# A change to a kernel

A Trainium2 kernel in Tile. Each change is traced through the code before it is run; then its result is given, and at the end why.

## The inputs

From the reference program:

~~~python
D_MODEL = 1024
BATCH = 1
SEQ = 512
DEPTH = 2
SSM_WIDTH = D_MODEL
MLSTM_WIDTH = D_MODEL
MIX_WIDTH = SSM_WIDTH + MLSTM_WIDTH
SSM_GROUP = 16
SSM_GROUPS = SSM_WIDTH // SSM_GROUP
SSM_STATE = 64
MLSTM_HEADS = 4
MLSTM_HEAD_DIM = MLSTM_WIDTH // MLSTM_HEADS
CONV_WIDTH = 4
MLSTM_CHUNK = 64
IN_COLS = 2 * SSM_WIDTH + 3 * MLSTM_WIDTH
EPS = 1e-6
kernel_name = "hybrid_s5_mlstm_parallel_heads"
_first_inputs = setup_inputs
_narrow_inputs = setup_inputs
~~~

The reference program's inputs, by name, type and shape:

~~~text
x: float32 [1, 512, 1024]
c: float32 [1, 1024]
norm_gain: float32 [2, 1024]
w_mod: float32 [2, 1024, 3072]
b_mod: float32 [2, 3072]
w_in: float32 [2, 1024, 5120]
ssm_lambda_re: float32 [2, 64, 64]
ssm_lambda_im: float32 [2, 64, 64]
ssm_log_dt: float32 [2, 64]
ssm_b_re: float32 [2, 64, 64, 16]
ssm_b_im: float32 [2, 64, 64, 16]
ssm_c_re: float32 [2, 64, 16, 64]
ssm_c_im: float32 [2, 64, 16, 64]
ssm_d: float32 [2, 1024]
ssm_w_glu: float32 [2, 1024, 1024]
ssm_b_glu: float32 [2, 1024]
ssm_out_gain: float32 [2, 1024]
m_conv_w: float32 [2, 4, 1024]
m_conv_b: float32 [2, 1024]
m_wq: float32 [2, 4, 256, 256]
m_wk: float32 [2, 4, 256, 256]
m_wv: float32 [2, 4, 256, 256]
m_w_gates: float32 [2, 3072, 8]
m_b_igate: float32 [2, 4]
m_b_fgate: float32 [2, 4]
m_norm_gain: float32 [2, 1024]
m_skip: float32 [2, 1024]
w_out: float32 [2, 2048, 1024]
final_gain: float32 [1024]
~~~

## The kernel

This version passes the check below. Parts that the changes do not touch are left out, as marked.

~~~python
import math
from contextlib import ExitStack
import concourse.bass as bass
import concourse.tile as tile
from concourse import mybir
from concourse._compat import with_exitstack
from concourse.masks import make_identity
F32 = mybir.dt.float32
F32R = mybir.dt.float32r
I32 = mybir.dt.int32
AF = mybir.ActivationFunctionType
ALU = mybir.AluOpType
PSUM = bass.MemoryType.PSUM
DRAM = bass.MemoryType.DRAM
P = 128
D = 1024
T = 512
KT = D // P
NL = 2
H = 4
DH = 256
G = 64
NS = 64
CG = 16
LCH = 8
NCH = T // LCH
EPS = 1e-6
_VEC = [("norm_gain", 8), ("b_mod", 24), ("b_glu", 8), ("out_gain", 8), ("conv_w", 32),
        ("conv_b", 8), ("m_gain", 8), ("skip", 8), ("final_gain", 8)]
VO = {}
_o = 0
for _n, _w in _VEC:
    VO[_n] = _o
    _o += _w
NV = _o
NM = 23
NW = 3
NY = 4
NSS = 11
@with_exitstack
def hybrid_trunk(ctx: ExitStack, tc: tile.TileContext, xT, c_col, vecs, w_mod, w_in, w_glu, w_out,
                 wqkv, wqkvT, wg, gb, s5p, s5b, s5c, s5d, outT, dbg=None):
    nc = tc.nc
    V, S, PE, GP, SY = nc.vector, nc.scalar, nc.tensor, nc.gpsimd, nc.sync
    const = ctx.enter_context(tc.tile_pool(name="const", bufs=1))
    mp = ctx.enter_context(tc.tile_pool(name="mp", bufs=NM))
    wp = ctx.enter_context(tc.tile_pool(name="wp", bufs=NW))
    yp = ctx.enter_context(tc.tile_pool(name="yp", bufs=NY))
    sp = ctx.enter_context(tc.tile_pool(name="sp", bufs=NSS))
    big = ctx.enter_context(tc.tile_pool(name="big", bufs=1))
    small = ctx.enter_context(tc.tile_pool(name="small", bufs=2))
    pp = ctx.enter_context(tc.tile_pool(name="pp", bufs=3, space=PSUM))
    pq = ctx.enter_context(tc.tile_pool(name="pq", bufs=4, space=PSUM))
    pg = ctx.enter_context(tc.tile_pool(name="pg", bufs=1, space=PSUM))
    dr = ctx.enter_context(tc.tile_pool(name="dr", bufs=1, space=DRAM))
    ctx.enter_context(tc.manual_schedule(engines={mybir.EngineType.SP, mybir.EngineType.PE}))
    ld = nc.sync.dma_start
    sto = nc.scalar.dma_start
    def mt(shape, dt=F32, name="m"):
        return mp.tile(shape, dt, tag="m", name=name)
    def wraw(shape, name):
        return wp.tile(shape, F32, tag="wr", name=name)
    def whl(shape, name):
        return (wp.tile(shape, F32R, tag="wh", name="wh_" + name),
                wp.tile(shape, F32R, tag="wl", name="wl_" + name))
    def sw_(shape, name):
        return sp.tile(shape, F32, tag="sw", bufs=3, name=name)
    def st_(shape, dt=F32, name="s"):
        return sp.tile(shape, dt, tag="s", name=name)
    def ptile(shape, name="q"):
        return pq.tile(shape, F32, tag="q", name=name)
    def r32(ap):
        return ap.bitcast(F32)
    def split(hi, lo, src, eng=None):
        S.activation(out=hi, in_=src, func=AF.Copy)
        (eng or V).tensor_tensor(out=lo, in0=src, in1=r32(hi), op=ALU.subtract)
    def rsqrt(out, x, shape):
        y = out
        V.tensor_scalar(out=y.bitcast(I32), in0=x.bitcast(I32), scalar1=-0.5,
                        scalar2=1597463007.0, op0=ALU.mult, op1=ALU.add)
        t = small.tile(shape, F32, tag="rs_t", name="rs_t")
        for _ in range(3):
            V.tensor_tensor(out=t, in0=y, in1=y, op=ALU.mult)
            V.scalar_tensor_tensor(out=t, in0=t, scalar=-0.5, in1=x, op0=ALU.mult, op1=ALU.mult)
            V.scalar_tensor_tensor(out=y, in0=t, scalar=1.5, in1=y, op0=ALU.add, op1=ALU.mult)
    ident = const.tile([P, P], F32, name="ident")
    make_identity(nc, ident)
    zeros = const.tile([P, T], F32, name="zeros")
    V.memset(zeros, 0.0)
    ones = const.tile([P, 2], F32, name="ones")
    V.memset(ones, 1.0)
    inv_d = const.tile([P, 1], F32, name="inv_d")
    V.memset(inv_d, 1.0 / D)
    sgn = const.tile([P, 1], F32, name="sgn")
    V.memset(sgn[0:64], -1.0)
    V.memset(sgn[64:128], 1.0)
    maskneg = const.tile([P, P], F32, name="maskneg")
    V.memset(maskneg, 0.0)
    GP.affine_select(out=maskneg, in_=maskneg, pattern=[[1, P]], base=0, channel_multiplier=-1,
                     compare_op=ALU.is_ge, fill=-1e30)
    onehot = const.tile([H, H, P], F32, name="onehot")
    V.tensor_copy(out=onehot, in_=ident[0:H, 0:H].unsqueeze(2).to_broadcast([H, H, P]))
    vec = const.tile([P, NL, NV], F32, name="vec")
    ld(out=vec, in_=vecs.rearrange("l p v -> p l v"))
    ccol = const.tile([P, KT], F32, name="ccol")
    ld(out=ccol, in_=c_col)
    gbt = const.tile([H, NL, 2], F32, name="gbt")
    ld(out=gbt, in_=gb.rearrange("l h t -> h l t"))
    spar = const.tile([P, NL, 3, G], F32, name="spar")
    ld(out=spar, in_=s5p.rearrange("l p t g -> p l t g"))
    def vcol(l, name, i):
        o = VO[name] + i
        return vec[:, l, o:o + 1]
    sc_t = const.tile([P, KT], F32, name="sc_t")
    S.activation(out=sc_t, in_=ccol, func=AF.Tanh, scale=0.5)
    silc = const.tile([P, KT], F32, name="silc")
    V.scalar_tensor_tensor(out=silc, in0=sc_t, scalar=1.0, in1=ccol, op0=ALU.add, op1=ALU.mult)
    V.tensor_scalar(out=silc, in0=silc, scalar1=0.5, scalar2=None, op0=ALU.mult)
    hb_glu = const.tile([P, NL, KT], F32, name="hb_glu")
    hskip = const.tile([P, NL, KT], F32, name="hskip")
    hgain = const.tile([P, NL, KT], F32, name="hgain")
    for dst, nm in ((hb_glu, "b_glu"), (hskip, "skip"), (hgain, "out_gain")):
        V.tensor_scalar(out=dst, in0=vec[:, :, VO[nm]:VO[nm] + KT], scalar1=0.5, scalar2=None,
                        op0=ALU.mult)
    Cp = [dr.tile([P, G, P], F32, name=f"Cp{l}") for l in range(NL)]
    K2 = [dr.tile([CG, G, 2 * LCH - 1, CG], F32, name=f"K2{l}") for l in range(NL)]
    Ud = [dr.tile([LCH, D, NCH], F32, name=f"Ud{l}") for l in range(NL)]
    Yd = [dr.tile([LCH, D, NCH], F32, name=f"Yd{l}") for l in range(NL)]
    Gd = [dr.tile([2, D, T], F32, name=f"Gd{l}") for l in range(NL)]
    X1 = dr.tile([D, T], F32, name="X1")
    a8r = const.tile([P, NL, 2, 32], F32, name="a8r")
    a8i = const.tile([P, NL, 2, 32], F32, name="a8i")
    def s5_params(l):
        cnt = [0]
        tmp = [mt([P, 16, G], name="part0"), st_([P, 8, G], name="part1")]
        def w_():
            cnt[0] += 1
            i = cnt[0] - 1
            return tmp[i // 16][:, i % 16]
        pw_ = mt([P, 2, G, 8], name="pw")
        tw = mt([P, 2, G, 8], name="tw")
        t0 = small.tile([P, 2, G], F32, tag="t0", name="t0")
        lre, lim, ldt = spar[:, l, 0], spar[:, l, 1], spar[:, l, 2]
        dt, mag, ph, n, sn, cs, ar, ai = (w_() for _ in range(8))
        S.activation(out=dt, in_=ldt, func=AF.Exp)
        V.tensor_tensor(out=mag, in0=lre, in1=dt, op=ALU.mult)
        S.activation(out=mag, in_=mag, func=AF.Exp)
        V.tensor_tensor(out=ph, in0=lim, in1=dt, op=ALU.mult)
        magic = 1.5 * 2.0 ** 23
        V.tensor_scalar(out=n, in0=ph, scalar1=1.0 / (2 * math.pi), scalar2=magic,
                        op0=ALU.mult, op1=ALU.add)
        V.tensor_scalar(out=n, in0=n, scalar1=magic, scalar2=None, op0=ALU.subtract)
# ... lines 153 to 157 left out
        V.tensor_scalar(out=ph, in0=ph, scalar1=0.5, scalar2=None, op0=ALU.mult)
        S.activation(out=cs, in_=ph, func=AF.Abs)
        V.tensor_scalar(out=cs, in0=cs, scalar1=-1.0, scalar2=math.pi / 2, op0=ALU.mult, op1=ALU.add)
        S.activation(out=sn, in_=ph, func=AF.Sin)
        S.activation(out=cs, in_=cs, func=AF.Sin)
        V.tensor_tensor(out=ai, in0=sn, in1=cs, op=ALU.mult)
        V.scalar_tensor_tensor(out=ai, in0=ai, scalar=2.0, in1=mag, op0=ALU.mult, op1=ALU.mult)
        V.tensor_tensor(out=sn, in0=sn, in1=sn, op=ALU.mult)
        V.tensor_scalar(out=sn, in0=sn, scalar1=-2.0, scalar2=1.0, op0=ALU.mult, op1=ALU.add)
        V.tensor_tensor(out=ar, in0=sn, in1=mag, op=ALU.mult)
# ... lines 168 to 170 left out
        V.tensor_copy(out=pr[:, :, 1], in_=ar)
        V.tensor_copy(out=pi[:, :, 1], in_=ai)
        u = st_([P, G, 8], name="pu")
        def cmul(orr, oi, xr, xi, yr, yi, uu):
            V.tensor_tensor(out=orr, in0=xr, in1=yr, op=ALU.mult)
            V.tensor_tensor(out=uu, in0=xi, in1=yi, op=ALU.mult)
            V.tensor_tensor(out=orr, in0=orr, in1=uu, op=ALU.subtract)
            V.tensor_tensor(out=oi, in0=xr, in1=yi, op=ALU.mult)
            V.tensor_tensor(out=uu, in0=xi, in1=yr, op=ALU.mult)
            V.tensor_tensor(out=oi, in0=oi, in1=uu, op=ALU.add)
# ... lines 181 to 196 left out
        V.tensor_tensor(out=den, in0=lre, in1=lre, op=ALU.mult)
        V.tensor_tensor(out=t, in0=lim, in1=lim, op=ALU.mult)
        V.tensor_tensor(out=den, in0=den, in1=t, op=ALU.add)
        V.reciprocal(out=den, in_=den)
        V.tensor_scalar(out=am, in0=ar, scalar1=-1.0, scalar2=None, op0=ALU.add)
        V.tensor_tensor(out=cr, in0=am, in1=lre, op=ALU.mult)
        V.tensor_tensor(out=t, in0=ai, in1=lim, op=ALU.mult)
        V.tensor_tensor(out=cr, in0=cr, in1=t, op=ALU.add)
        V.tensor_tensor(out=cr, in0=cr, in1=den, op=ALU.mult)
        V.tensor_tensor(out=ci, in0=ai, in1=lre, op=ALU.mult)
        V.tensor_tensor(out=t, in0=am, in1=lim, op=ALU.mult)
        V.tensor_tensor(out=ci, in0=ci, in1=t, op=ALU.subtract)
        V.tensor_tensor(out=ci, in0=ci, in1=den, op=ALU.mult)
        wr, wi = st_([P, G, 8], name="wr"), st_([P, G, 8], name="wi")
        def arrange(o1, o2, xr, xi):
            V.tensor_copy(out=o1[0:64], in_=xr[0:64])
            V.tensor_scalar(out=o1[64:128], in0=xi[64:128], scalar1=-1.0, scalar2=None, op0=ALU.mult)
            V.tensor_scalar(out=o2[0:64], in0=xi[0:64], scalar1=-1.0, scalar2=None, op0=ALU.mult)
            V.tensor_scalar(out=o2[64:128], in0=xr[64:128], scalar1=-1.0, scalar2=None, op0=ALU.mult)
# ... lines 216 to 218 left out
        shp = [P, G, 8]
        cmul(wr, wi, pr, pi, c1r.unsqueeze(2).to_broadcast(shp), c1i.unsqueeze(2).to_broadcast(shp), u)
        arrange(tw[:, 0], tw[:, 1], wr, wi)
        V.tensor_scalar(out=pi, in0=pi, scalar1=sgn, scalar2=None, op0=ALU.mult)
        return pw_, t0, tw
    def zero_k2(l):
        z = zeros[0:CG, 0:(LCH - 1) * CG]
        sto(out=K2[l][:, :, 0:LCH - 1, :].rearrange("c g k d -> c g (k d)"),
                     in_=z.unsqueeze(1).to_broadcast([CG, G, (LCH - 1) * CG]))
    GB = 8
    def s5_in_prep(l, pw_, t0, bws):
        kt = mt([P, G, CG], name="kt")
        for b in range(G // GB):
            gs = slice(b * GB, b * GB + GB)
            bt_in = st_([P, 2, GB, CG], name="bt_in")
            ld(out=bt_in, in_=s5b[l, :, :, gs, :])
            ct_in = st_([P, 2, GB, CG], name="ct_in")
            ld(out=ct_in, in_=s5c[l, :, :, gs, :])
            shp = [P, GB, LCH, CG]
            bt = mt(shp, name="bt")
            bu = mt(shp, name="bu")
            V.tensor_tensor(out=bt, in0=pw_[:, 0, gs, :].unsqueeze(3).to_broadcast(shp),
                            in1=bt_in[:, 0].unsqueeze(2).to_broadcast(shp), op=ALU.mult)
            V.tensor_tensor(out=bu, in0=pw_[:, 1, gs, :].unsqueeze(3).to_broadcast(shp),
                            in1=bt_in[:, 1].unsqueeze(2).to_broadcast(shp), op=ALU.mult)
            V.tensor_tensor(out=bt, in0=bt, in1=bu, op=ALU.add)
            c0 = small.tile([P, GB, CG], F32, tag="c0", name="c0")
            c0u = small.tile([P, GB, CG], F32, tag="c0u", name="c0u")
            shc = [P, GB, CG]
            V.tensor_tensor(out=c0, in0=t0[:, 0, gs].unsqueeze(2).to_broadcast(shc), in1=ct_in[:, 0], op=ALU.mult)
            V.tensor_tensor(out=c0u, in0=t0[:, 1, gs].unsqueeze(2).to_broadcast(shc), in1=ct_in[:, 1], op=ALU.mult)
            V.tensor_tensor(out=c0, in0=c0, in1=c0u, op=ALU.add)
            kps = ptile([P, GB, CG], "kps")
            for g in range(GB):
                PE.matmul(kps[:, g, :], lhsT=bt[:, g].rearrange("p k c -> p (k c)"),
                          rhs=c0[:, g, :], start=True, stop=True)
            S.activation(out=kt[:, gs, :], in_=kps, func=AF.Copy)
            bp = mt([P, GB, P], name="bp")
            for hf in range(2):
                tp = ptile([P, 4, P], "tp")
                for g in range(4):
                    PE.transpose(tp[:, g, :], bt[:, 4 * hf + g].rearrange("p k c -> p (k c)"), ident)
                S.activation(out=bp[:, 4 * hf:4 * hf + 4, :], in_=tp, func=AF.Copy)
            bws.append(bp)
            if b == G // GB - 1:
                dd = small.tile([CG, G], F32, tag="dd", name="dd")
                ld(out=dd, in_=s5d[l])
                ddg = mt([CG, G, CG], name="ddg")
                V.tensor_tensor(out=ddg, in0=dd.unsqueeze(2).to_broadcast([CG, G, CG]),
                                in1=ident[0:CG, 0:CG].unsqueeze(1).to_broadcast([CG, G, CG]), op=ALU.mult)
                V.tensor_tensor(out=kt[0:CG], in0=kt[0:CG], in1=ddg, op=ALU.add)
                for tau in range(LCH):
                    sto(out=K2[l][:, :, LCH - 1 + tau, :], in_=kt[tau * CG:(tau + 1) * CG])
            yield
    def s5_out_prep(l, tw):
        for b in range(G // GB):
            gs = slice(b * GB, b * GB + GB)
            ct_in = st_([P, 2, GB, CG], name="ct_in2")
            ld(out=ct_in, in_=s5c[l, :, :, gs, :])
            shp = [P, GB, LCH, CG]
            cw = yp.tile(shp, F32, tag="y", name="cp")
            cu = yp.tile(shp, F32, tag="y", name="cu")
            GP.tensor_tensor(out=cw, in0=tw[:, 0, gs, :].unsqueeze(3).to_broadcast(shp),
                             in1=ct_in[:, 0].unsqueeze(2).to_broadcast(shp), op=ALU.mult)
            GP.tensor_tensor(out=cu, in0=tw[:, 1, gs, :].unsqueeze(3).to_broadcast(shp),
                             in1=ct_in[:, 1].unsqueeze(2).to_broadcast(shp), op=ALU.mult)
            GP.tensor_tensor(out=cw, in0=cw, in1=cu, op=ALU.add)
            sto(out=Cp[l][:, gs, :], in_=cw.rearrange("p g k c -> p g (k c)"))
            yield
    def s5_out_w(l, b):
        gs = slice(b * GB, b * GB + GB)
        cw = mt([P, GB, P], name="cw")
        ld(out=cw, in_=Cp[l][:, gs, :])
        dw = mt([P, GB, P], name="dw")
        for u in range(LCH):
            ld(out=dw[u * CG:(u + 1) * CG],
               in_=K2[l][:, gs, u:u + LCH, :].rearrange("c g k d -> c g (k d)"))
        return cw, dw
    modc = const.tile([P, NL, 24], F32, name="modc")
    def mod_part(l, part):
        acc = mt([P, D], name="macc")
        for k in range(KT):
            wt = wraw([P, D], "wmod")
            ld(out=wt, in_=w_mod[l, k * P:(k + 1) * P, part * D:(part + 1) * D])
            if k == 0:
                V.tensor_scalar(out=acc, in0=wt, scalar1=silc[:, 0:1], scalar2=None, op0=ALU.mult)
            else:
                V.scalar_tensor_tensor(out=acc, in0=wt, scalar=silc[:, k:k + 1], in1=acc,
                                       op0=ALU.mult, op1=ALU.add)
            if k == KT - 1:
                ps = ptile([P, KT], "mps")
                for m in range(KT):
                    PE.matmul(ps[:, m:m + 1], lhsT=acc[:, m * P:(m + 1) * P], rhs=ones[:, 0:1],
                              start=True, stop=True)
                o = VO["b_mod"] + part * KT
                V.tensor_tensor(out=modc[:, l, part * KT:(part + 1) * KT], in0=ps, in1=vec[:, l, o:o + KT],
                                op=ALU.add)
                if part == 1:
                    g = VO["norm_gain"]
                    V.scalar_tensor_tensor(out=modc[:, l, 8:16], in0=modc[:, l, 8:16], scalar=1.0,
                                           in1=vec[:, l, g:g + 8], op0=ALU.add, op1=ALU.mult)
            yield
    def rstd_rows(acc, eps, mul=1.0):
        ss = ptile([P, 4], "ss")
        for j in range(4):
            PE.matmul(ss[:, j:j + 1], lhsT=acc[:, j * P:(j + 1) * P], rhs=inv_d, start=True, stop=True)
        xs = small.tile([P, 4], F32, tag="ss_x", name="ss_x")
        V.tensor_scalar(out=xs, in0=ss, scalar1=eps, scalar2=None, op0=ALU.add)
        rs = small.tile([P, 4], F32, tag="ss_r", name="ss_r")
        rsqrt(rs, xs, [P, 4])
        row = ptile([P, T], "row")
        for j in range(4):
            PE.matmul(row[:, j * P:(j + 1) * P], lhsT=rs[:, j:j + 1].to_broadcast([P, P]), rhs=ident,
                      start=True, stop=True)
        return row
    def sumsq(acc, x, first):
        if first:
            S.activation(out=acc, in_=x, func=AF.Square)
        else:
            q = st_([P, T], name="sq")
            S.activation(out=q, in_=x, func=AF.Square)
            GP.tensor_tensor(out=acc, in0=acc, in1=q, op=ALU.add)
    def load_w(src, name):
        raw = wraw([P, KT, P], name="wr_" + name)
        ld(out=raw, in_=src.rearrange("(k p) n -> p k n", p=P))
        hi, lo = whl([P, KT, P], name)
        split(hi, lo, raw, GP)
        return hi, lo
    def mm3(ps, w, a, first, last):
        PE.matmul(ps, lhsT=w[0], rhs=a[0], start=first, stop=False)
        PE.matmul(ps, lhsT=w[0], rhs=a[1], start=False, stop=False)
        PE.matmul(ps, lhsT=w[1], rhs=a[0], start=False, stop=last)
    def proj(ps, w, acts, first=True, last=True):
        for k in range(KT):
            mm3(ps, (w[0][:, k, :], w[1][:, k, :]), acts[k], first and k == 0, last and k == KT - 1)
    def pair_tiles(dt, name):
        return [mt([P, 2, T], dt, name=f"{name}{i}") for i in range(4)]
    def acts_of(hi, lo):
        return [(hi[k // 2][:, k % 2, :], lo[k // 2][:, k % 2, :]) for k in range(KT)]
    def step(gen, n=1):
        if gen is not None:
            for _ in range(n):
                next(gen, None)
    def chain(*gens):
        for g in gens:
            yield from g
    x_t = big.tile([P, KT, T], F32, tag="big", name="x")
    ld(out=x_t, in_=xT.rearrange("(k p) n -> p k n", p=P))
    step(chain(mod_part(0, 1), mod_part(0, 0)), 99)
    mods = chain(mod_part(0, 2), mod_part(1, 1), mod_part(1, 0), mod_part(1, 2))
    acc0 = st_([P, T], name="acc_x")
    for k in range(KT):
        sumsq(acc0, x_t[:, k, :], k == 0)
    xrow = rstd_rows(acc0, EPS)
    for l in range(NL):
        zero_k2(l)
    par = [None] * NL
    bws = [[] for _ in range(NL)]
    preps = [None] * NL
    outps = [None] * NL
    def start_prep(l):
        par[l] = s5_params(l)
        preps[l] = s5_in_prep(l, par[l][0], par[l][1], bws[l])
        outps[l] = s5_out_prep(l, par[l][2])
    for l in range(NL):
        hh = pair_tiles(F32R, "hh")
        hl = pair_tiles(F32R, "hl")
        for i in range(4):
            for j in range(2):
                k = 2 * i + j
                V.tensor_tensor(out=x_t[:, k], in0=x_t[:, k], in1=xrow, op=ALU.mult)
                V.tensor_scalar(out=x_t[:, k], in0=x_t[:, k], scalar1=modc[:, l, 8 + k:9 + k],
                                scalar2=modc[:, l, k:k + 1], op0=ALU.mult, op1=ALU.add)
                split(hh[i][:, j], hl[i][:, j], x_t[:, k], GP if k % 2 else V)
        hact = acts_of(hh, hl)
        if l == 0:
            start_prep(0)
        def ssm_in_unit(m):
            w = load_w(w_in[l, :, m * P:(m + 1) * P], "si")
            ps = pp.tile([P, T], F32, tag="p", name="ps_si")
            proj(ps, w, hact)
            ut = st_([P, LCH, NCH], name="ut")
            S.activation(out=ut, in_=ps.rearrange("p (n s) -> p s n", s=LCH), func=AF.Copy)
            sto(out=Ud[l][:, m * P:(m + 1) * P, :].rearrange("s c n -> c s n"), in_=ut)
        xms = [None] * H
        xc = [mt([P, 2, T], F32, name=f"xc{h}") for h in range(H)]
        vf = [None] * H
        def min_unit(m):
            h, j = divmod(m, 2)
            if j == 0:
                xms[h] = mt([P, 2, T], name="xm")
            w = load_w(w_in[l, :, 2 * D + m * P:2 * D + (m + 1) * P], "mi")
            ps = pp.tile([P, T], F32, tag="p", name="ps_mi")
            proj(ps, w, hact)
            xm = xms[h]
            S.activation(out=xm[:, j], in_=ps, func=AF.Copy)
            cv = st_([P, T], name="cv")
            V.tensor_scalar(out=cv, in0=xm[:, j], scalar1=vcol(l, "conv_w", 3 * 8 + m),
                            scalar2=vcol(l, "conv_b", m), op0=ALU.mult, op1=ALU.add)
            for tap in range(3):
                sh = 3 - tap
                V.scalar_tensor_tensor(out=cv[:, sh:], in0=xm[:, j, 0:T - sh],
                                       scalar=vcol(l, "conv_w", tap * 8 + m), in1=cv[:, sh:],
                                       op0=ALU.mult, op1=ALU.add)
            th = st_([P, T], name="cth")
            S.activation(out=th, in_=cv, func=AF.Tanh, scale=0.5)
            V.scalar_tensor_tensor(out=xc[h][:, j], in0=th, scalar=1.0, in1=cv, op0=ALU.add, op1=ALU.mult)
        gm = pg.tile([P, 16, 8], F32, tag="g", name="gm")
        gw = {}
        def fold_unit(h):
            if h == 0:
                gw["t"] = mt([P, 24, 8], name="wgt")
                ld(out=gw["t"], in_=wg[l])
                V.tensor_scalar(out=gw["t"][:, 8:16], in0=gw["t"][:, 8:16], scalar1=1.0 / 16, scalar2=None,
                                op0=ALU.mult)
            wgt = gw["t"]
            wT = []
            for t3 in range(3):
                t_ = sw_([P, 2, DH], "wT")
                ld(out=t_, in_=wqkvT[l, t3, h].rearrange("(e p) d -> p e d", p=P))
                wT.append(t_)
            for dtl in range(2):
                ds_ = slice(dtl * P, (dtl + 1) * P)
                for n in range(4):
                    ti, e = divmod(n, 2)
                    PE.matmul(gm[:, 2 * h + dtl, :], lhsT=wT[ti][:, e, ds_],
                              rhs=wgt[:, ti * 8 + 2 * h + e, :], start=n == 0, stop=n == 3)
                for e in range(2):
                    PE.matmul(gm[:, 8 + 2 * h + dtl, :], lhsT=wT[2][:, e, ds_],
                              rhs=wgt[:, 16 + 2 * h + e, :], start=e == 0, stop=e == 1)
            if h == H - 1:
                gmf = small.tile([P, 16, 8], F32, tag="gmf", name="gmf")
                V.tensor_scalar(out=gmf[:, 0:8], in0=gm[:, 0:8], scalar1=0.5, scalar2=None, op0=ALU.mult)
                V.tensor_copy(out=gmf[:, 8:16], in_=gm[:, 8:16])
                gl = [mt([P, 8, P], F32R, name=f"gl{i}") for i in range(2)]
                gw["gl"] = gl
                for i in range(2):
                    for j in range(2):
                        V.tensor_copy(out=gl[i][:, 4 * j:4 * j + 4], in_=zeros.rearrange("p (a b) -> p a b", a=4))
                    src = gmf[:, 8 * i:8 * i + 8]
                    for j in range(2):
                        V.tensor_copy(out=gl[i][:, :, 32 * j:32 * j + 4], in_=src[:, :, 4 * j:4 * j + 4])
                        V.tensor_tensor(out=gl[i][:, :, 64 + 32 * j:68 + 32 * j], in0=src[:, :, 4 * j:4 * j + 4],
                                        in1=r32(gl[i][:, :, 32 * j:32 * j + 4]), op=ALU.subtract)
                gw["ps"] = pg.tile([P, T], F32, tag="g", name="gps")
        def gate_mm(h, s_, hi, lo):
            for j in range(2):
                for t_, ap in enumerate((hi, lo)):
                    PE.matmul(gw["ps"], lhsT=gw["gl"][1 - s_][:, 2 * h + j, :], rhs=ap[:, j, :],
                              start=(h == 0 and s_ == 0 and j == 0 and t_ == 0),
                              stop=(h == 3 and s_ == 1 and j == 1 and t_ == 1))
# ... lines 470 to 496 left out
        def ub_load():
            for b in range(4):
                u = yp.tile([P, 16, NCH], F32, tag="y", name="ub")
                for tau in range(LCH):
                    ld(out=u[tau * CG:(tau + 1) * CG],
                       in_=Ud[l][LCH - 1 - tau, b * 256:(b + 1) * 256, :].rearrange("(g c) n -> c g n", c=CG))
                ub.append(u)
        def v5_unit(b):
            if b == 0:
                s5["st"] = big.tile([P, NCH, 2, 32], F32, tag="big", name="st")
                V.memset(s5["st"][:, 0], 0.0)
            st = s5["st"]
            vps = ptile([P, GB, NCH], "vps")
            for g in range(GB):
                gg = b * GB + g
                PE.matmul(vps[:, g, :], lhsT=bws[l][b][:, g, :], rhs=ub[gg // 16][:, gg % 16, :],
                          start=True, stop=True)
            g2, p0 = divmod(b * GB, 32)
            for r in range(2):
                S.activation(out=st[64 * g2:64 * g2 + 64, 1:NCH, r, p0:p0 + GB],
                             in_=vps[64 * r:64 * r + 64, :, 0:NCH - 1].rearrange("p g n -> p n g"),
                             func=AF.Copy)
        def scan_gen():
            st = s5["st"]
            for n in range(1, NCH):
                ta = small.tile([P, 2, 32], F32, tag="sc_a", name="sc_a")
                tb = small.tile([P, 2, 32], F32, tag="sc_b", name="sc_b")
                V.tensor_tensor(out=ta, in0=a8r[:, l], in1=st[:, n - 1], op=ALU.mult)
                V.tensor_tensor(out=tb, in0=a8i[:, l], in1=st[:, n - 1, ::-1, :], op=ALU.mult)
                V.tensor_tensor(out=ta, in0=ta, in1=st[:, n], op=ALU.add)
                V.tensor_tensor(out=st[:, n], in0=ta, in1=tb, op=ALU.add)
                yield
        yts = {}
        def y5_unit(b8):
# ... lines 531 to 546 left out
            for g in range(GB):
                PE.matmul(yps[:, g, :], lhsT=dw[:, g, :], rhs=ub[b][:, hf * GB + g, :],
                          start=True, stop=False)
                PE.matmul(yps[:, g, :], lhsT=cw[:, g, :], rhs=sc[:, g, :], start=False, stop=True)
            q = st_([P, GB, NCH], name="gq")
            S.activation(out=q, in_=yps, func=AF.Square)
            V.scalar_tensor_tensor(out=q, in0=q, scalar=1.0 / 0.044715, in1=yps, op0=ALU.add, op1=ALU.mult)
            S.activation(out=q, in_=q, func=AF.Tanh, scale=math.sqrt(2 / math.pi) * 0.044715)
            V.scalar_tensor_tensor(out=yt[:, hf * GB:(hf + 1) * GB, :], in0=q, scalar=1.0, in1=yps,
                                   op0=ALU.add, op1=ALU.mult)
            if hf == 1:
                for j in range(LCH):
                    sto(out=Yd[l][j, b * 256:(b + 1) * 256, :].rearrange("(g c) n -> c g n", c=CG),
                        in_=yt[j * CG:(j + 1) * CG])
        def gate_unit(which, m):
            o = (4 * D, D)[which]
            w = load_w(w_in[l, :, o + m * P:o + (m + 1) * P], "ga")
            ps = pp.tile([P, T], F32, tag="p", name="ps_ga")
            proj(ps, w, hact)
            th = st_([P, T], name="gath")
            S.activation(out=th, in_=ps, func=AF.Tanh, scale=0.5)
            V.scalar_tensor_tensor(out=th, in0=th, scalar=1.0, in1=ps, op0=ALU.add, op1=ALU.mult)
            sto(out=Gd[l][which, m * P:(m + 1) * P, :], in_=th)
        sgo = [None] * H
        wos = {}
        def o_unit(u):
            h, t2 = divmod(u, 2)
            if t2 == 0:
                sgo[h] = mt([P, 4, DH], name="sgo")
                wo = []
                for kh2 in range(2):
                    raw = wraw([P, 4, DH], "wr_o")
                    ld(out=raw, in_=w_in[l, kh2 * 512:(kh2 + 1) * 512,
                                         3 * D + h * DH:3 * D + (h + 1) * DH]
                       .rearrange("(k p) n -> p k n", p=P))
                    whi, wlo = whl([P, 4, DH], "o")
                    split(whi, wlo, raw, GP)
                    wo.append((whi, wlo))
                wos[h] = wo
            wo = wos[h]
            ps = pp.tile([P, 2, DH], F32, tag="p", name="ps_o")
            for tt in range(2):
                i = 2 * t2 + tt
                ts = slice(i * P, (i + 1) * P)
                for k in range(KT):
                    a = (hact[k][0][:, ts], hact[k][1][:, ts])
                    b_ = (wo[k // 4][0][:, k % 4, :], wo[k // 4][1][:, k % 4, :])
                    mm3(ps[:, tt, :], a, b_, k == 0, k == KT - 1)
            S.activation(out=sgo[h][:, 2 * t2:2 * t2 + 2, :], in_=ps, func=AF.Tanh, scale=0.5)
        rows = {}
        def gate_rows():
            gps = gw["ps"]
            def row(name):
                return st_([H, T], name="row_" + name)
# ... lines 601 to 615 left out
        def gate_cols():
            cps = ptile([P, 2, 4, H], "cps")
            for q_, src in enumerate((rows["gi"], rows["mm"])):
                for j in range(4):
                    PE.transpose(cps[:, q_, j, :], src[:, j * P:(j + 1) * P], ident[0:H, 0:H])
            rcol = small.tile([P, 4, H], F32, tag="rcol", name="rcol")
            V.tensor_copy(out=rcol, in_=cps[:, 0])
            ecol = small.tile([P, 4, H], F32, tag="ecol", name="ecol")
            S.activation(out=ecol, in_=cps[:, 1], func=AF.Exp, scale=-1.0)
            rows.update(rcol=rcol, ecol=ecol)
        hd = [dict() for _ in range(H)]
        def qk_unit(h):
            xch = yp.tile([P, 2, T], F32R, tag="y", name="xch2")
            xcl = yp.tile([P, 2, T], F32R, tag="y", name="xcl2")
# ... lines 630 to 653 left out
        def s_unit(h):
# ... lines 655 to 658 left out
            pa_h = wp.tile([P, 1024], F32R, tag="wh", name="pa_h")
            pa_l = wp.tile([P, 1024], F32R, tag="wl", name="pa_l")
# ... lines 661 to 688 left out
        def pv_unit(h):
# ... lines 690 to 692 left out
            mv = small.tile([P, 4, 2], F32, tag="mv", name="mv")
            rc = small.tile([P, 4], F32, tag="rc", name="rc")
            for j in range(4):
# ... lines 696 to 703 left out
                bs = small.tile([P, 6], F32, tag="bs", name="bs")
# ... lines 705 to 708 left out
            var = small.tile([P, 4], F32, tag="var", name="var")
# ... lines 710 to 712 left out
            rs = small.tile([P, 4], F32, tag="ln_r", name="ln_r")
# ... lines 714 to 740 left out
        def y_load():
            for i in range(4):
                y2[i] = yp.tile([P, 2, LCH, NCH], F32, tag="y", name="y2")
                yh[i] = mt([P, 2, T], F32R, name="yh")
                yl[i] = mt([P, 2, T], F32R, name="yl")
                for e in range(2):
                    ld(out=y2[i][:, e], in_=Yd[l][:, (2 * i + e) * P:(2 * i + e + 1) * P, :].rearrange("j c n -> c j n"))
                for e in range(2):
                    split(yh[i][:, e].rearrange("p (n j) -> p n j", j=LCH),
                          yl[i][:, e].rearrange("p (n j) -> p n j", j=LCH),
                          y2[i][:, e].rearrange("p j n -> p n j"))
            gy["act"] = acts_of(yh, yl)
            gy["acc"] = st_([P, T], name="acc_y")
        def glu_unit(m):
            w = load_w(w_glu[l, :, m * P:(m + 1) * P], "gl")
            ps = pp.tile([P, T], F32, tag="p", name="ps_gl")
            proj(ps, w, gy["act"])
            th = st_([P, T], name="gth")
            S.activation(out=th, in_=ps, func=AF.Tanh, scale=0.25, bias=hb_glu[:, l, m:m + 1])
            yv = y2[m // 2][:, m % 2].rearrange("p j n -> p n j")
            V.scalar_tensor_tensor(out=yv, in0=th.rearrange("p (n j) -> p n j", j=LCH), scalar=1.0, in1=yv,
                                   op0=ALU.add, op1=ALU.mult)
            accy = gy["acc"]
            if m == 0:
                S.activation(out=accy.rearrange("p (n j) -> p n j", j=LCH), in_=yv, func=AF.Square)
            else:
                q = st_([P, T], name="sq")
                S.activation(out=q.rearrange("p (n j) -> p n j", j=LCH), in_=yv, func=AF.Square)
                GP.tensor_tensor(out=accy, in0=accy, in1=q, op=ALU.add)
        sh_ = [None] * 4
        sl_ = [None] * 4
        def s_gate(yrow):
            for i in range(4):
                sh_[i] = mt([P, 2, T], F32R, name="sh")
                sl_[i] = mt([P, 2, T], F32R, name="sl")
                for e in range(2):
                    m = 2 * i + e
                    gt = st_([P, T], name="gt_s")
                    ld(out=gt, in_=Gd[l][1, m * P:(m + 1) * P, :])
                    yv = y2[i][:, e].rearrange("p j n -> p n j")
                    V.scalar_tensor_tensor(out=gt.rearrange("p (n j) -> p n j", j=LCH),
                                           in0=gt.rearrange("p (n j) -> p n j", j=LCH),
                                           scalar=hgain[:, l, m:m + 1], in1=yv, op0=ALU.mult, op1=ALU.mult)
                    V.tensor_tensor(out=gt, in0=gt, in1=yrow, op=ALU.mult)
                    split(sh_[i][:, e], sl_[i][:, e], gt, GP if e else V)
        for m in range(KT):
            ssm_in_unit(m)
            if l == 0 or m < 4:
                step(preps[l], 1)
            if l == 0:
                step(outps[0], 1)
        min_unit(0)
        ub_load()
        min_unit(1)
        for m in range(2, 6):
            min_unit(m)
            v5_unit(2 * (m - 2))
            v5_unit(2 * (m - 2) + 1)
            fold_unit(m - 2)
        min_unit(6)
# ... lines 801 to 803 left out
        scan = scan_gen()
        step(scan, 8)
        gate_unit(1, 0)
        step(scan, 8)
        v_unit(2)
        step(scan, 8)
# ... lines 810 to 853 left out
        nx = big.tile([P, KT, T], F32, tag="big", name="nx")
        accx = st_([P, T], name="acc_x")
        xsrc = xT if l == 0 else X1
        mact = acts_of(mh, ml)
        ops_ = {}
        def out_m(m):
            ops_[m] = pp.tile([P, T], F32, tag="p", name="ps_out")
            wm = load_w(w_out[l, D:2 * D, m * P:(m + 1) * P], "om")
            proj(ops_[m], wm, mact, True, False)
        def out_s(m):
            ws = load_w(w_out[l, 0:D, m * P:(m + 1) * P], "os")
            ps = ops_.pop(m)
            proj(ps, ws, acts_of(sh_, sl_), False, True)
            xo = st_([P, T], name="xo")
            ld(out=xo, in_=xsrc[m * P:(m + 1) * P, :])
            V.scalar_tensor_tensor(out=nx[:, m], in0=ps, scalar=modc[:, l, 16 + m:17 + m], in1=xo,
                                   op0=ALU.mult, op1=ALU.add)
            if l + 1 < NL:
                sto(out=X1[m * P:(m + 1) * P, :], in_=nx[:, m])
            sumsq(accx, nx[:, m], m == 0)
        out_m(0)
        yrow_ps = rstd_rows(gy["acc"], 16 * EPS)
        yrow = st_([P, T], name="yrow")
        S.activation(out=yrow, in_=yrow_ps, func=AF.Copy)
        s_gate(yrow)
        out_m(1)
        out_m(2)
        for m in range(KT):
            out_s(m)
            if m + 3 < KT:
                out_m(m + 3)
            if l + 1 < NL:
                if m == 0:
                    start_prep(l + 1)
                elif m >= 4:
                    step(preps[l + 1])
                step(outps[l + 1])
        xrow = rstd_rows(accx, EPS)
        x_t = nx
    for k in range(KT):
        o = VO["final_gain"] + k
        V.scalar_tensor_tensor(out=x_t[:, k], in0=x_t[:, k], scalar=vec[:, 0, o:o + 1], in1=xrow,
                               op0=ALU.mult, op1=ALU.mult)
        sto(out=outT[k * P:(k + 1) * P], in_=x_t[:, k])
def _layout(inputs):
    import numpy as np
    f = {k: np.asarray(v) for k, v in inputs.items()}
    def cols(a):
        return np.swapaxes(a.reshape(a.shape[0], -1, P), 1, 2)
    def dup(a):
        t = np.swapaxes(a, 1, 2)
        return np.concatenate([t, t], axis=1)
    cw = f["m_conv_w"].reshape(NL, -1)
# ... lines 907 to 915 left out
    s5c = np.stack([np.concatenate([cr, cr], 1), np.concatenate([ci, ci], 1)], axis=2)
# ... lines 917 to 934 left out
_INS = ["xT", "c_col", "vecs", "w_mod", "w_in", "w_glu", "w_out", "wqkv", "wqkvT", "wg", "gb",
        "s5p", "s5b", "s5c", "s5d"]
def kernel(**inputs):
# ... lines 938 to 944 left out
    for name in _INS:
        a = np.ascontiguousarray(laid[name])
        arrays[f"in_{name}_dram"] = a
        args.append(nc.dram_tensor(f"in_{name}_dram", a.shape, mybir.dt.from_np(a.dtype),
                                   kind="ExternalInput").ap())
    args.append(nc.dram_tensor("out_0_dram", (D, T), F32, kind="ExternalOutput").ap())
# ... lines 951 to 955 left out
~~~

## The check

Each version is built for the chip and then run in the instruction-level simulator with its race detector on. The run must end, and the outputs must be finite and agree with the reference within bounds. A version can fail by a data race, a semaphore race, a deadlock, NaN or inf, wrong values, a read of memory that it has not written, or a refusal by the build. The simulator fills memory that was never written with NaN and refuses most reads of bytes that still belong to an earlier tile. Tile gives a tile its slot at its first write; tiles of one tag take their slots in the order in which the code first writes them, while other ready work may be reordered; a deadlock over slots is found when the kernel is built.

## Change 1, to the kernel above

~~~diff
--- before.py
+++ after.py
@@ -37,6 +37,8 @@
 NW = 3
 NY = 4
 NSS = 11
+NSTART = 6
+LA = 2
 @with_exitstack
 def hybrid_trunk(ctx: ExitStack, tc: tile.TileContext, xT, c_col, vecs, w_mod, w_in, w_glu, w_out,
                  wqkv, wqkvT, wg, gb, s5p, s5b, s5c, s5d, outT, dbg=None):
@@ -130,6 +132,7 @@
     X1 = dr.tile([D, T], F32, name="X1")
     a8r = const.tile([P, NL, 2, 32], F32, name="a8r")
     a8i = const.tile([P, NL, 2, 32], F32, name="a8i")
+    hh = hl = None
     def s5_params(l):
         cnt = [0]
         tmp = [mt([P, 16, G], name="part0"), st_([P, 8, G], name="part1")]
@@ -272,18 +275,20 @@
             yield
     def s5_out_prep(l, tw):
         for b in range(G // GB):
-            gs = slice(b * GB, b * GB + GB)
             ct_in = st_([P, 2, GB, CG], name="ct_in2")
-            ld(out=ct_in, in_=s5c[l, :, :, gs, :])
-            shp = [P, GB, LCH, CG]
-            cw = yp.tile(shp, F32, tag="y", name="cp")
-            cu = yp.tile(shp, F32, tag="y", name="cu")
-            GP.tensor_tensor(out=cw, in0=tw[:, 0, gs, :].unsqueeze(3).to_broadcast(shp),
-                             in1=ct_in[:, 0].unsqueeze(2).to_broadcast(shp), op=ALU.mult)
-            GP.tensor_tensor(out=cu, in0=tw[:, 1, gs, :].unsqueeze(3).to_broadcast(shp),
-                             in1=ct_in[:, 1].unsqueeze(2).to_broadcast(shp), op=ALU.mult)
-            GP.tensor_tensor(out=cw, in0=cw, in1=cu, op=ALU.add)
-            sto(out=Cp[l][:, gs, :], in_=cw.rearrange("p g k c -> p g (k c)"))
+            ld(out=ct_in, in_=s5c[l, :, :, b * GB:(b + 1) * GB, :])
+            for hf in range(2):
+                o = slice(hf * GB // 2, (hf + 1) * GB // 2)
+                gs = slice(b * GB + hf * GB // 2, b * GB + (hf + 1) * GB // 2)
+                shp = [P, GB // 2, LCH, CG]
+                cw = st_(shp, name="cp")
+                cu = st_(shp, name="cu")
+                GP.tensor_tensor(out=cw, in0=tw[:, 0, gs, :].unsqueeze(3).to_broadcast(shp),
+                                 in1=ct_in[:, 0, o].unsqueeze(2).to_broadcast(shp), op=ALU.mult)
+                GP.tensor_tensor(out=cu, in0=tw[:, 1, gs, :].unsqueeze(3).to_broadcast(shp),
+                                 in1=ct_in[:, 1, o].unsqueeze(2).to_broadcast(shp), op=ALU.mult)
+                GP.tensor_tensor(out=cw, in0=cw, in1=cu, op=ALU.add)
+                sto(out=Cp[l][:, gs, :], in_=cw.rearrange("p g k c -> p g (k c)"))
             yield
     def s5_out_w(l, b):
         gs = slice(b * GB, b * GB + GB)
@@ -338,12 +343,49 @@
             q = st_([P, T], name="sq")
             S.activation(out=q, in_=x, func=AF.Square)
             GP.tensor_tensor(out=acc, in0=acc, in1=q, op=ALU.add)
-    def load_w(src, name):
-        raw = wraw([P, KT, P], name="wr_" + name)
-        ld(out=raw, in_=src.rearrange("(k p) n -> p k n", p=P))
-        hi, lo = whl([P, KT, P], name)
-        split(hi, lo, raw, GP)
-        return hi, lo
+    def w_src(l, key):
+        kind, m = key[0], key[1]
+        c = slice(m * P, (m + 1) * P)
+        if kind == "in":
+            return w_in[l, :, c].rearrange("(k p) n -> p k n", p=P)
+        if kind == "gl":
+            return w_glu[l, :, c].rearrange("(k p) n -> p k n", p=P)
+        if kind == "om":
+            return w_out[l, D:2 * D, c].rearrange("(k p) n -> p k n", p=P)
+        if kind == "os":
+            return w_out[l, 0:D, c].rearrange("(k p) n -> p k n", p=P)
+        h, kh = divmod(m, 2)
+        return w_in[l, kh * 512:(kh + 1) * 512, 3 * D + h * DH:3 * D + (h + 1) * DH] \
+            .rearrange("(k p) n -> p k n", p=P)
+    plan = []
+    for l in range(NL):
+        ks = [("in", m) for m in range(NSTART if l == 0 else 0, KT)]
+        ks += [("in", 2 * KT + m) for m in range(KT)]
+        ks += [("in", KT + m) for m in range(KT)] + [("in", 4 * KT + m) for m in range(KT)]
+        ks += [("o", u) for u in range(8)]
+        ks += [("gl", m) for m in range(KT)]
+        ks += [("om", 0), ("om", 1), ("om", 2), ("os", 0)]
+        for m in range(1, KT):
+            ks += [("os", m)] + ([("om", m + 2)] if m + 2 < KT else [])
+        plan += [(l, k) for k in ks]
+    wq = {"used": 0, "made": 0}
+    ready = {}
+    def prefetch():
+        while wq["made"] < len(plan) and wq["made"] - wq["used"] < LA:
+            l, key = plan[wq["made"]]
+            wq["made"] += 1
+            shape = [P, 4, DH] if key[0] == "o" else [P, KT, P]
+            raw = wraw(shape, name="wr_" + key[0])
+            ld(out=raw, in_=w_src(l, key))
+            hi, lo = whl(shape, key[0])
+            split(hi, lo, raw, GP)
+            ready[(l, key)] = (hi, lo)
+    def weight(l, *key):
+        assert plan[wq["used"]] == (l, key), (plan[wq["used"]], l, key)
+        prefetch()
+        wq["used"] += 1
+        prefetch()
+        return ready.pop((l, key))
     def mm3(ps, w, a, first, last):
         PE.matmul(ps, lhsT=w[0], rhs=a[0], start=first, stop=False)
         PE.matmul(ps, lhsT=w[0], rhs=a[1], start=False, stop=False)
@@ -363,15 +405,13 @@
         for g in gens:
             yield from g
     x_t = big.tile([P, KT, T], F32, tag="big", name="x")
-    ld(out=x_t, in_=xT.rearrange("(k p) n -> p k n", p=P))
-    step(chain(mod_part(0, 1), mod_part(0, 0)), 99)
+    for k in range(KT):
+        ld(out=x_t[:, k], in_=xT[k * P:(k + 1) * P])
     mods = chain(mod_part(0, 2), mod_part(1, 1), mod_part(1, 0), mod_part(1, 2))
     acc0 = st_([P, T], name="acc_x")
     for k in range(KT):
         sumsq(acc0, x_t[:, k, :], k == 0)
     xrow = rstd_rows(acc0, EPS)
-    for l in range(NL):
-        zero_k2(l)
     par = [None] * NL
     bws = [[] for _ in range(NL)]
     preps = [None] * NL
@@ -380,26 +420,73 @@
         par[l] = s5_params(l)
         preps[l] = s5_in_prep(l, par[l][0], par[l][1], bws[l])
         outps[l] = s5_out_prep(l, par[l][2])
+    def scale_x():
+        for k in range(KT):
+            V.tensor_tensor(out=x_t[:, k], in0=x_t[:, k], in1=xrow, op=ALU.mult)
+    def h_tile(l, k):
+        S.activation(out=x_t[:, k], in_=x_t[:, k], func=AF.Identity, scale=modc[:, l, 8 + k:9 + k],
+                     bias=modc[:, l, k:k + 1])
+        split(hh[k // 2][:, k % 2], hl[k // 2][:, k % 2], x_t[:, k], GP if k % 2 else V)
+    def u_store(l, m, ps):
+        ut = st_([P, LCH, NCH], name="ut")
+        S.activation(out=ut, in_=ps.rearrange("p (n s) -> p s n", s=LCH), func=AF.Copy)
+        sto(out=Ud[l][:, m * P:(m + 1) * P, :].rearrange("s c n -> c s n"), in_=ut)
+    hh = pair_tiles(F32R, "hh")
+    hl = pair_tiles(F32R, "hl")
+    scale_x()
+    ps0 = [pp.tile([P, T], F32, tag="p", name="ps_si") if m < 3 else ptile([P, T], "ps_si2")
+           for m in range(NSTART)]
+    for k in range(KT):
+        acc = st_([P, 2, P], name="macc0")
+        for k4 in range(2):
+            wt = mt([P, 4, 2, P], name="wmod0")
+            for part in range(2):
+                ld(out=wt[:, :, part],
+                   in_=w_mod[0, k4 * 512:(k4 + 1) * 512, part * D + k * P:part * D + (k + 1) * P]
+                   .rearrange("(k p) n -> p k n", p=P))
+            for j in range(4):
+                sc = silc[:, 4 * k4 + j:4 * k4 + j + 1]
+                if k4 == 0 and j == 0:
+                    V.tensor_scalar(out=acc, in0=wt[:, j], scalar1=sc, scalar2=None, op0=ALU.mult)
+                else:
+                    V.scalar_tensor_tensor(out=acc, in0=wt[:, j], scalar=sc, in1=acc, op0=ALU.mult, op1=ALU.add)
+        raw = wraw([P, NSTART * P], "wr_0")
+        ld(out=raw, in_=w_in[0, k * P:(k + 1) * P, 0:NSTART * P])
+        whi, wlo = whl([P, NSTART * P], "0")
+        split(whi, wlo, raw, GP)
+        mps = pg.tile([P, 2], F32, tag="g", name="mps0")
+        for part in range(2):
+            PE.matmul(mps[:, part:part + 1], lhsT=acc[:, part], rhs=ones[:, 0:1], start=True, stop=True)
+        o, g = VO["b_mod"], VO["norm_gain"] + k
+        V.tensor_tensor(out=modc[:, 0, k:k + 1], in0=mps[:, 0:1], in1=vec[:, 0, o + k:o + k + 1], op=ALU.add)
+        V.scalar_tensor_tensor(out=modc[:, 0, 8 + k:9 + k], in0=mps[:, 1:2], scalar=1.0,
+                               in1=vec[:, 0, o + 8 + k:o + 9 + k], op0=ALU.add, op1=ALU.add)
+        V.tensor_tensor(out=modc[:, 0, 8 + k:9 + k], in0=modc[:, 0, 8 + k:9 + k], in1=vec[:, 0, g:g + 1],
+                        op=ALU.mult)
+        h_tile(0, k)
+        a = (hh[k // 2][:, k % 2], hl[k // 2][:, k % 2])
+        for m in range(NSTART):
+            ms = slice(m * P, (m + 1) * P)
+            mm3(ps0[m], (whi[:, ms], wlo[:, ms]), a, k == 0, k == KT - 1)
+    for m in range(NSTART):
+        u_store(0, m, ps0[m])
     for l in range(NL):
-        hh = pair_tiles(F32R, "hh")
-        hl = pair_tiles(F32R, "hl")
-        for i in range(4):
-            for j in range(2):
-                k = 2 * i + j
-                V.tensor_tensor(out=x_t[:, k], in0=x_t[:, k], in1=xrow, op=ALU.mult)
-                V.tensor_scalar(out=x_t[:, k], in0=x_t[:, k], scalar1=modc[:, l, 8 + k:9 + k],
-                                scalar2=modc[:, l, k:k + 1], op0=ALU.mult, op1=ALU.add)
-                split(hh[i][:, j], hl[i][:, j], x_t[:, k], GP if k % 2 else V)
+        if l > 0:
+            hh = pair_tiles(F32R, "hh")
+            hl = pair_tiles(F32R, "hl")
+            scale_x()
+            for k in range(KT):
+                h_tile(l, k)
         hact = acts_of(hh, hl)
         if l == 0:
             start_prep(0)
+            for l2 in range(NL):
+                zero_k2(l2)
         def ssm_in_unit(m):
-            w = load_w(w_in[l, :, m * P:(m + 1) * P], "si")
+            w = weight(l, "in", m)
             ps = pp.tile([P, T], F32, tag="p", name="ps_si")
             proj(ps, w, hact)
-            ut = st_([P, LCH, NCH], name="ut")
-            S.activation(out=ut, in_=ps.rearrange("p (n s) -> p s n", s=LCH), func=AF.Copy)
-            sto(out=Ud[l][:, m * P:(m + 1) * P, :].rearrange("s c n -> c s n"), in_=ut)
+            u_store(l, m, ps)
         xms = [None] * H
         xc = [mt([P, 2, T], F32, name=f"xc{h}") for h in range(H)]
         vf = [None] * H
@@ -407,7 +494,7 @@
             h, j = divmod(m, 2)
             if j == 0:
                 xms[h] = mt([P, 2, T], name="xm")
-            w = load_w(w_in[l, :, 2 * D + m * P:2 * D + (m + 1) * P], "mi")
+            w = weight(l, "in", 2 * KT + m)
             ps = pp.tile([P, T], F32, tag="p", name="ps_mi")
             proj(ps, w, hact)
             xm = xms[h]
@@ -559,8 +646,7 @@
                     sto(out=Yd[l][j, b * 256:(b + 1) * 256, :].rearrange("(g c) n -> c g n", c=CG),
                         in_=yt[j * CG:(j + 1) * CG])
         def gate_unit(which, m):
-            o = (4 * D, D)[which]
-            w = load_w(w_in[l, :, o + m * P:o + (m + 1) * P], "ga")
+            w = weight(l, "in", (4, 1)[which] * KT + m)
             ps = pp.tile([P, T], F32, tag="p", name="ps_ga")
             proj(ps, w, hact)
             th = st_([P, T], name="gath")
@@ -573,16 +659,7 @@
             h, t2 = divmod(u, 2)
             if t2 == 0:
                 sgo[h] = mt([P, 4, DH], name="sgo")
-                wo = []
-                for kh2 in range(2):
-                    raw = wraw([P, 4, DH], "wr_o")
-                    ld(out=raw, in_=w_in[l, kh2 * 512:(kh2 + 1) * 512,
-                                         3 * D + h * DH:3 * D + (h + 1) * DH]
-                       .rearrange("(k p) n -> p k n", p=P))
-                    whi, wlo = whl([P, 4, DH], "o")
-                    split(whi, wlo, raw, GP)
-                    wo.append((whi, wlo))
-                wos[h] = wo
+                wos[h] = [weight(l, "o", 2 * h), weight(l, "o", 2 * h + 1)]
             wo = wos[h]
             ps = pp.tile([P, 2, DH], F32, tag="p", name="ps_o")
             for tt in range(2):
@@ -752,7 +829,7 @@
             gy["act"] = acts_of(yh, yl)
             gy["acc"] = st_([P, T], name="acc_y")
         def glu_unit(m):
-            w = load_w(w_glu[l, :, m * P:(m + 1) * P], "gl")
+            w = weight(l, "gl", m)
             ps = pp.tile([P, T], F32, tag="p", name="ps_gl")
             proj(ps, w, gy["act"])
             th = st_([P, T], name="gth")
@@ -783,17 +860,17 @@
                                            scalar=hgain[:, l, m:m + 1], in1=yv, op0=ALU.mult, op1=ALU.mult)
                     V.tensor_tensor(out=gt, in0=gt, in1=yrow, op=ALU.mult)
                     split(sh_[i][:, e], sl_[i][:, e], gt, GP if e else V)
-        for m in range(KT):
+        for m in range(NSTART if l == 0 else 0, KT):
             ssm_in_unit(m)
-            if l == 0 or m < 4:
-                step(preps[l], 1)
-            if l == 0:
-                step(outps[0], 1)
+            step(preps[l], 2 if l == 0 else 1)
+            step(outps[l], 1)
         min_unit(0)
         ub_load()
         min_unit(1)
         for m in range(2, 6):
             min_unit(m)
+            step(preps[l], 1)
+            step(outps[l], 1)
             v5_unit(2 * (m - 2))
             v5_unit(2 * (m - 2) + 1)
             fold_unit(m - 2)
@@ -858,10 +935,10 @@
         ops_ = {}
         def out_m(m):
             ops_[m] = pp.tile([P, T], F32, tag="p", name="ps_out")
-            wm = load_w(w_out[l, D:2 * D, m * P:(m + 1) * P], "om")
+            wm = weight(l, "om", m)
             proj(ops_[m], wm, mact, True, False)
         def out_s(m):
-            ws = load_w(w_out[l, 0:D, m * P:(m + 1) * P], "os")
+            ws = weight(l, "os", m)
             ps = ops_.pop(m)
             proj(ps, ws, acts_of(sh_, sl_), False, True)
             xo = st_([P, T], name="xo")
@@ -878,14 +955,16 @@
         s_gate(yrow)
         out_m(1)
         out_m(2)
-        for m in range(KT):
-            out_s(m)
-            if m + 3 < KT:
-                out_m(m + 3)
+        out_s(0)
+        for m in range(1, KT + 1):
+            if m < KT:
+                out_s(m)
+                if m + 2 < KT:
+                    out_m(m + 2)
             if l + 1 < NL:
-                if m == 0:
+                if m == 1:
                     start_prep(l + 1)
-                elif m >= 4:
+                elif m >= 5:
                     step(preps[l + 1])
                 step(outps[l + 1])
         xrow = rstd_rows(accx, EPS)
~~~

### Trace

1. The diff, in order.
   - `NSTART = 6`, `LA = 2`, and `hh = hl = None` at trunk scope.
   - `s5_out_prep`: `cw`/`cu` move from tag `y` to tag `s`, in halves of 4 groups.
   - `load_w` goes. `w_src`, `plan`, `prefetch` and `weight` come in, over tags `wr`, `wh`, `wl` (3 slots each).
   - `x_t` is loaded per k; `mod_part(0, 1)` and `mod_part(0, 0)` are no longer run; `zero_k2` moves.
   - `scale_x`, `h_tile`, `u_store` and a fused start loop use tags `s`, `m`, `wr`/`wh`/`wl`, `g`, and six PSUM banks `ps0`.
   - The unit functions take `weight(...)`; `o_unit` takes two in a row.
   - The ssm loop starts at 6 for l=0. Steps of `preps` and `outps` change there and in the min loop.
   - The output loop runs m = 1..8, with `start_prep(l + 1)` at 1.

2. Half tiles in `s5_out_prep`. `[P, 4, 8, 16]` is 512 fp32, 2 KiB, equal to `[P, T]` in tag `s`. For b=7, hf=1, `o` is 4:8 and `gs` is 60:64. GpSimd touches only SBUF here. The move also matters for slots: `ub_load` fills all four `y` slots, and `outps` is now stepped after it. With tag `s` that clash does not arise.

3. PSUM in the start loop. Tag `p` gives 3 banks, tag `q` has 4, tag `g` has 1. `xrow` holds one `q` bank until `scale_x` has read it, and `ps0[3..5]` take three; `ss` was released after `xs`. The six groups lie in six banks, each with start at k=0 and stop at k=7, so the PSUM page's warning about two open groups in one bank does not bite. `mps` has two columns in one bank, both start=True single matmuls; the second clears bits, not data, so column 0 survives.

4. Modulation values. For k=0, `wt[:, :, part]` takes `[P, 4, P]` from rows k4*512.. and columns part*1024+0..127. `silc` index 4*k4+j covers 0..7. `acc[:, part]` contracted with `ones` gives 128 outputs on partitions. Column 8+k gets mps1 + 1 + b_mod[8+k], then times `norm_gain` k. This equals the former part 1 result, and part 0 gets mps0 + b_mod[k]. Both `modc` columns are written before `h_tile(0, k)` reads them. For k=7 the columns are 7 and 15.

5. Legality of `h_tile`. The ScalarE page allows per-partition pointer operands for scale and bias; `modc[:, l, 8 + k:9 + k]` is `[P, 1]`. In `h_tile`, `hh`, `hl` and `x_t` are trunk variables, rebound before each layer's calls, so l=1 reads `nx`. Each VectorE op on `mps` has only one PSUM input.

6. Ud. `u_store(0, m, ps0[m])` covers m=0..5 and `ssm_in_unit` covers 6 and 7. All 1024 rows are written before `ub_load` is traced.

7. Plan against use. For l=0: in 6,7; then 16..23 for `min_unit`; then 8..15 for `gate_unit(1, ·)`; then 32..39. The first printed gate is `gate_unit(1, 0)`, key ("in", 8), which fits if `min_unit(7)` sits in lines 801 to 803. The later gate and o order is in lines left out. The tail is om0, om1, om2, os0, then os1, om3, ... os5, om7, os6, os7. The code calls out_s(0), then in the loop out_s(1), out_m(3), ... out_s(5), out_m(7), out_s(6), out_s(7). They agree, and three `p` banks suffice.

8. `wh` slots. After `weight` for unit m, live tiles are m, m+1, m+2: three slots, with m+2 taking the slot of m-1, whose matmuls are already traced. This closes for single units. In `o_unit`, two calls leave 2h, 2h+1, 2h+2 with slots and 2h+3 waiting on 2h. Is there a cycle? The odd `o_unit` needs only 2h and 2h+1, both placed. A `pa_h` traced between the two o units would queue behind 2h+3. If `pv_unit` also stood there, the ordered PE queue would block before the release. That interleaving is in lines 810 to 853, left out; the danger stays open, unproved.

9. `m` slots in the min loop, m=4 step (23 slots). hh/hl 8, xc 3, xm 3, pw/tw/kt 3 make 17. `bws` 4 and 5 make 19, `wgt` 20, bt and bu 22, and bp is at most 23. At m=2: 8+2+2+3 = 15, bws 0..3 make 19, bt, bu and bp 22. No printed line exceeds the pool.

10. Are `bws` entries present when `v5_unit` indexes them? `preps[0]`: ssm m=6,7 step 2 each, giving batches 0..3. Min m=2 gives batch 4, m=3 batch 5, m=4 batch 6, m=5 batch 7. `v5_unit` reads 0,1 at m=2 and 6,7 at m=5. The count is 2*2 + 4 = 8 and closes, with K2[0] stored at batch 7.

11. The same count for `outps[0]`. It has `G // GB` = 8 yields, each storing one 8-group block of `Cp[0]`. The ssm loop `for m in range(NSTART if l == 0 else 0, KT)` now has two trips with `step(outps[l], 1)`: batches 0 and 1. The min loop m=2..5 adds batches 2, 3, 4, 5. The total is 6. The earlier code had eight trips with `step(outps[0], 1)`.

12. Who writes batches 6 and 7, groups 48..63? The output loop steps `outps[l + 1]`, which at l=0 is `outps[1]`; it gets steps at m=1..8, eight in all, complete. At l=1, `step(outps[l], 1)` again touches only `outps[1]`. No printed line steps `outps[0]` further. Lines 801 to 803 and 810 to 853 are left out. They are unchanged (the hunk offset is 77 on both sides), and in the passing version `outps[0]` was exhausted before them, so nothing there needed to step it.

13. Who reads them? `s5_out_w(l, b)` does `ld(out=cw, in_=Cp[l][:, gs, :])`, and `y5_unit` multiplies with `lhsT=cw[:, g, :]`. Its call line is left out, but the output needs all 64 groups, so b=6 and b=7 read `Cp[0][:, 48:64, :]`, 16 groups × 128 values per partition never stored. `Cp` is a DRAM tile with no other printed writer. That memory holds the NaN fill, which would go through `yps`, Tanh and `Yd` into the output.

14. Preps of layer 1: m=5..8 give four steps, and the ssm loop gives the other four; extra steps hit `next(gen, None)` and do nothing. `start_prep(1)` at m=1 precedes its first step. `out_m(7)` at m=5 is the last reader of mh/ml before the first prep of that loop, as the old spacing had it. This place is sound.

15. Weighing. The certain fault on the printed lines is the short count: six of eight `Cp[0]` blocks are written, two are read unwritten. A slot cycle around `pa_h` and the doubled o prefetch would be met sooner, at build, but rests on unseen order. The forecast is a failure by a read of DRAM that was never written, showing as NaN if the simulator lets the load through.

Verdict before the run: it reads memory that it has not written, or goes out of bounds (chance of passing: 9 in 100).

### Result

The version produced NaN or inf.

~~~text
NonfiniteError: Cp0_129 has 131072 nan elements, 100%
~~~

## Trying a fix

Steps 11 to 13 found it: `Cp0_129` is `Cp[0]`, and 131072 is 128 × 8 × 128, one `s5_out_w` load, wholly unwritten. The repair must supply two steps of `outps[0]`; the ssm loop, whose trips were cut, can double its step as it does for `preps`.

~~~diff
--- before.py
+++ after.py
@@ -864,5 +864,5 @@
             ssm_in_unit(m)
             step(preps[l], 2 if l == 0 else 1)
-            step(outps[l], 1)
+            step(outps[l], 2 if l == 0 else 1)
         min_unit(0)
         ub_load()
~~~

Layer 0 now makes 2 × 2 + 4 = 8 steps, so all 64 groups of `Cp[0]` are stored; layer 1 already had eight. Two more batches in the ssm loop take ten further short-lived tiles of tag `s`, which has 11 slots, and no tile of tag `m`. The failing version got past the build, so a new slot cycle is unlikely. A second fault behind the NaN, in lines left out, remains the larger risk. Chance of passing: 85 in 100.

The patched version passed the check.

The run confirms the count: with four batches of `outps[0]` in the ssm loop and four in the min loop, the check passes; the patched version was not run on a chip. The patch cures the fault. It only brings back the two batches that the change had dropped, and it gives up no part of the change. The feared second fault in lines left out did not show. Layer 1 already had its eight steps, so no other printed place needs mending.

## Why change 1 failed

The rule is from the check's text: memory never written holds NaN. By the code, a generator writes only the blocks that its steps reach. Before the change, the ssm loop's eight trips at l=0 exhausted `outps[0]`. That the failing load is b=6, not b=7, is likely, since the call is left out. A chip would be harmed too: by the code nothing stores those blocks, so the matmuls on `cw` would use whatever the DRAM held (not run).

The trace in hindsight. The forecast named the right fault, though the verdict classed it as a read of unwritten memory and the run reported it as NaN, the form step 15 allowed for. The message names `Cp[0]` itself, not the output to which step 13 carried the NaN. Step 11 decided it with "The total is 6" against eight yields, and steps 12 and 13 carried it to the read.

Step 13 names 16 missing groups. The message covers one 8-group load, likely the first met. Step 12 rested partly on left-out lines, argued from their being unchanged, and step 13 on the unseen call of `s5_out_w`.

Step 8 left open a slot cycle around `pa_h` and the doubled o prefetch, and step 7 the unseen gate and o order. The failing version built and reached the run, and the patched version passed, so both doubts close for this schedule.

To carry over. When a change shortens a loop that also advances a generator, or moves its steps elsewhere, add up the `step` calls that reach each generator, in whichever layer they stand, and see that each block is stored before it is read.
